# MoE expert weights: the low-part subtraction for down-projection units of the first run moved from the vector engine to GpSimd, with two ready counters

A Trainium2 kernel in raw Bass, reviewed for correctness before it was run.

## The reference

~~~python
import math
import jax, jax.numpy as jnp
from jax import lax
import numpy as np
D_MODEL = 1024
BATCH = 1
SEQ = 256
DEPTH = 2
GRID_W = 64
CTX_LEN = 256
DIFF_HEADS = D_MODEL // 256
DIFF_QK_DIM = 64
DIFF_V_DIM = 2 * DIFF_QK_DIM
DIFF_WIDTH = DIFF_HEADS * DIFF_V_DIM
GLA_HEADS = D_MODEL // 256
GLA_DK = 64
GLA_DV = 128
GLA_WIDTH = GLA_HEADS * GLA_DV
GLA_GATE_RANK = 16
GLA_GATE_NORMALIZER = 16.0
GLA_CHUNK = 64
MIX_WIDTH = DIFF_WIDTH + GLA_WIDTH
Q_BLOCK = 128
ROPE_THETA = 10000.0
D_FF = 2816
N_EXPERTS = 8
TOP_K = 2
N_DENSE = (DEPTH + 1) // 2
N_MOE = DEPTH // 2
N_MOD = 6
EPS = 1e-6
IN_SIZES = (2 * DIFF_HEADS * DIFF_QK_DIM, 2 * DIFF_HEADS * DIFF_QK_DIM, DIFF_WIDTH, GLA_HEADS * GLA_DK, GLA_HEADS * GLA_DK, GLA_WIDTH, GLA_WIDTH, 2 * GLA_GATE_RANK)
IN_OFFSETS = tuple(int(o) for o in np.cumsum(IN_SIZES)[:-1])
N_IN = int(sum(IN_SIZES))
kernel_name = 'hybrid_diffattn_gla_moe_dit_block'
def rms_norm(x, g):
    xf = x.astype(jnp.float32)
    y = xf * lax.rsqrt(jnp.mean(xf * xf, axis=-1, keepdims=True) + EPS)
    return (y * g.astype(jnp.float32)).astype(x.dtype)
def rope_tables(n_tokens, dtype):
    rows_n = n_tokens // GRID_W
    row = jnp.repeat(jnp.arange(rows_n), GRID_W).astype(jnp.float32)
    col = jnp.tile(jnp.arange(GRID_W), rows_n).astype(jnp.float32)
    n_freq = DIFF_QK_DIM // 4
    inv = ROPE_THETA ** (-jnp.arange(n_freq, dtype=jnp.float32) / n_freq)
    ang_r = row[:, None] * inv
    ang_c = col[:, None] * inv
    return (jnp.cos(ang_r).astype(dtype), jnp.sin(ang_r).astype(dtype),
            jnp.cos(ang_c).astype(dtype), jnp.sin(ang_c).astype(dtype))
def apply_rot(x, cos, sin):
    x1, x2 = jnp.split(x, 2, axis=-1)
    c = cos[None, :, None, :]
    s = sin[None, :, None, :]
    return jnp.concatenate([x1 * c - x2 * s, x1 * s + x2 * c], axis=-1)
def rope_2d(x, tabs):
    cr, sr, cc, sc = tabs
    half = x.shape[-1] // 2
    return jnp.concatenate([apply_rot(x[..., :half], cr, sr), apply_rot(x[..., half:], cc, sc)], axis=-1)
def diff_attn_core(q1, q2, k1, k2, v, lam):
    scale = DIFF_QK_DIM ** -0.5
    s1 = jnp.einsum('bqhd,bkhd->bhqk', q1, k1).astype(jnp.float32) * scale
    s2 = jnp.einsum('bqhd,bkhd->bhqk', q2, k2).astype(jnp.float32) * scale
    a = jax.nn.softmax(s1, axis=-1) - lam * jax.nn.softmax(s2, axis=-1)
    return jnp.einsum('bhqk,bkhe->bqhe', a.astype(v.dtype), v)
def diff_attn_blocked(q1, q2, k1, k2, v, lam):
    b, s, h, d = q1.shape
    nb = s // Q_BLOCK
    to_blocks = lambda q: q.reshape(b, nb, Q_BLOCK, h, d).transpose(1, 0, 2, 3, 4)
    o = lax.map(lambda qq: diff_attn_core(qq[0], qq[1], k1, k2, v, lam), (to_blocks(q1), to_blocks(q2)))
    return o.transpose(1, 0, 2, 3, 4).reshape(b, s, h, v.shape[-1])
def gla_chunked(q, k, v, glog, s0):
    b, s, h, dk = q.shape
    dv = v.shape[-1]
    C = GLA_CHUNK
    nc = s // C
    f32 = jnp.float32
    qc = q.reshape(b, nc, C, h, dk).astype(f32)
    kc = k.reshape(b, nc, C, h, dk).astype(f32)
    vc = v.reshape(b, nc, C, h, dv).astype(f32)
    g = jnp.cumsum(glog.reshape(b, nc, C, h, dk).astype(f32), axis=2)
    g_last = g[:, :, -1:]
    g_mid = g[:, :, C // 2 - 1:C // 2]
    att = jnp.einsum('bnihk,bnjhk->bnhij', qc * jnp.exp(g - g_mid), kc * jnp.exp(g_mid - g))
    att = jnp.where(jnp.tril(jnp.ones((C, C), dtype=bool)), att, 0.0)
    o_intra = jnp.einsum('bnhij,bnjhv->bnihv', att, vc)
    ds = jnp.einsum('bnjhk,bnjhv->bnhkv', kc * jnp.exp(g_last - g), vc)
    decay = jnp.exp(g_last[:, :, 0])
    def step(state, inp):
        dec, d_s = inp
        return dec[..., None] * state + d_s, state
    s_final, s_prev = lax.scan(step, s0.astype(f32), (jnp.moveaxis(decay, 1, 0), jnp.moveaxis(ds, 1, 0)))
    s_prev = jnp.moveaxis(s_prev, 0, 1)
    o_inter = jnp.einsum('bnihk,bnhkv->bnihv', qc * jnp.exp(g), s_prev)
    o = (o_intra + o_inter).reshape(b, s, h, dv).astype(v.dtype)
    return o, s_final
def gla_bidir(q, k, v, gl_f, gl_b, s0_f, s0_b):
    flip = lambda t: t[:, ::-1]
    o_f, s_f = gla_chunked(q, k, v, gl_f, s0_f)
    o_b, s_b = gla_chunked(flip(q), flip(k), flip(v), flip(gl_b), s0_b)
    return o_f + flip(o_b), s_f, s_b
def gla_gates(glr, gate_w2, gate_b):
    b, s = glr.shape[:2]
    z = jnp.einsum('bsdr,drk->bsdk', glr, gate_w2) + gate_b
    gl = (jax.nn.log_sigmoid(z.astype(jnp.float32)) / GLA_GATE_NORMALIZER).reshape(b, s, 2, GLA_HEADS, GLA_DK)
    return gl[:, :, 0], gl[:, :, 1]
def split_proj(p):
    b, s = p.shape[:2]
    dq, dk, dv, gq, gk, gv, gg, glr = jnp.split(p, IN_OFFSETS, axis=-1)
    dq = dq.reshape(b, s, DIFF_HEADS, 2, DIFF_QK_DIM)
    dk = dk.reshape(b, s, DIFF_HEADS, 2, DIFF_QK_DIM)
    dv = dv.reshape(b, s, DIFF_HEADS, DIFF_V_DIM)
    gq = gq.reshape(b, s, GLA_HEADS, GLA_DK) * (GLA_DK ** -0.5)
    gk = gk.reshape(b, s, GLA_HEADS, GLA_DK)
    gv = gv.reshape(b, s, GLA_HEADS, GLA_DV)
    glr = glr.reshape(b, s, 2, GLA_GATE_RANK)
    return dq[..., 0, :], dq[..., 1, :], dk[..., 0, :], dk[..., 1, :], dv, gq, gk, gv, gg, glr
def token_mixer(h_lat, h_ctx, w_in, gate_w2, gate_b, lam_vec, lam_init, subln_g, onorm_g, w_out, rope_tabs, with_ctx_out):
    f32 = jnp.float32
    lv = lam_vec.astype(f32)
    lam = jnp.exp(jnp.sum(lv[0] * lv[1])) - jnp.exp(jnp.sum(lv[2] * lv[3])) + lam_init
    q1l, q2l, k1l, k2l, vl, gql, gkl, gvl, ggl, glrl = split_proj(h_lat @ w_in)
    q1c, q2c, k1c, k2c, vc, gqc, gkc, gvc, ggc, glrc = split_proj(h_ctx @ w_in)
    q1l, q2l, k1l, k2l = (rope_2d(t, rope_tabs) for t in (q1l, q2l, k1l, k2l))
    k1a = jnp.concatenate([k1c, k1l], axis=1)
    k2a = jnp.concatenate([k2c, k2l], axis=1)
    va = jnp.concatenate([vc, vl], axis=1)
    od_lat = diff_attn_blocked(q1l, q2l, k1a, k2a, va, lam)
    gf_c, gb_c = gla_gates(glrc, gate_w2, gate_b)
    gf_l, gb_l = gla_gates(glrl, gate_w2, gate_b)
    s0 = jnp.zeros((h_ctx.shape[0], GLA_HEADS, GLA_DK, GLA_DV), f32)
    og_ctx, s_f, s_b = gla_bidir(gqc, gkc, gvc, gf_c, gb_c, s0, s0)
    og_lat, _, _ = gla_bidir(gql, gkl, gvl, gf_l, gb_l, s_f, s_b)
    def merge(o_diff, o_gla, g_out):
        b, s = o_diff.shape[:2]
        od = (rms_norm(o_diff, subln_g) * (1.0 - lam_init)).reshape(b, s, DIFF_WIDTH)
        og = rms_norm(o_gla, onorm_g).reshape(b, s, GLA_WIDTH) * jax.nn.silu(g_out)
        return jnp.concatenate([od, og], axis=-1) @ w_out
    y_lat = merge(od_lat, og_lat, ggl)
    y_ctx = None
    if with_ctx_out:
        od_ctx = diff_attn_core(q1c, q2c, k1c, k2c, vc, lam)
        y_ctx = merge(od_ctx, og_ctx, ggc)
    return y_lat, y_ctx
def swiglu(h, w1, w3, w2):
    return (jax.nn.silu(h @ w1) * (h @ w3)) @ w2
def moe_ffn(h, router, w1, w3, w2):
    shape = h.shape
    ht = h.reshape(-1, shape[-1])
    logits = (ht @ router).astype(jnp.float32)
    top_v, top_i = lax.top_k(logits, TOP_K)
    wts = jax.nn.softmax(top_v, axis=-1)
    combine = jnp.sum(jax.nn.one_hot(top_i, N_EXPERTS, dtype=jnp.float32) * wts[..., None], axis=1).astype(h.dtype)
    def expert_step(acc, p):
        e1, e3, e2, cw = p
        return acc + cw[:, None] * swiglu(ht, e1, e3, e2), None
    out, _ = lax.scan(expert_step, jnp.zeros_like(ht), (w1, w3, w2, combine.T))
    return out.reshape(shape)
def setup_inputs(seed: int = 0) -> dict:
    key = jax.random.key(seed)
    ks = jax.random.split(key, 24)
    f32 = jnp.float32
    nrm = lambda k, shape, s: jax.random.normal(k, shape, f32) * s
    gain = lambda k, shape: 1.0 + 0.02 * jax.random.normal(k, shape, f32)
    return {
        'x': nrm(ks[0], (BATCH, SEQ, D_MODEL), 1.0),
        'c': nrm(ks[1], (BATCH, D_MODEL), 1.0),
        'ctx': nrm(ks[2], (BATCH, CTX_LEN, D_MODEL), 1.0),
        'c_ctx': nrm(ks[3], (D_MODEL,), 1.0),
        'w_mod': nrm(ks[4], (DEPTH, D_MODEL, N_MOD * D_MODEL), 0.5 * D_MODEL ** -0.5),
        'b_mod': nrm(ks[5], (DEPTH, N_MOD * D_MODEL), 0.02),
        'g_pre_mix': gain(ks[6], (DEPTH, D_MODEL)),
        'g_post_mix': gain(ks[7], (DEPTH, D_MODEL)),
        'g_pre_ffn': gain(ks[8], (DEPTH, D_MODEL)),
        'g_post_ffn': gain(ks[9], (DEPTH, D_MODEL)),
        'w_in': nrm(ks[10], (DEPTH, D_MODEL, N_IN), D_MODEL ** -0.5),
        'gla_gate_w2': nrm(ks[11], (DEPTH, 2, GLA_GATE_RANK, GLA_HEADS * GLA_DK), GLA_GATE_RANK ** -0.5),
        'gla_gate_b': nrm(ks[12], (DEPTH, 2, GLA_HEADS * GLA_DK), 0.1),
        'diff_lambda': nrm(ks[13], (DEPTH, 4, DIFF_QK_DIM), 0.1),
        'diff_subln': gain(ks[14], (DEPTH, DIFF_V_DIM)),
        'gla_onorm': gain(ks[15], (DEPTH, GLA_DV)),
        'w_out': nrm(ks[16], (DEPTH, MIX_WIDTH, D_MODEL), MIX_WIDTH ** -0.5),
        'ffn_w1': nrm(ks[17], (N_DENSE, D_MODEL, D_FF), D_MODEL ** -0.5),
        'ffn_w3': nrm(ks[18], (N_DENSE, D_MODEL, D_FF), D_MODEL ** -0.5),
        'ffn_w2': nrm(ks[19], (N_DENSE, D_FF, D_MODEL), D_FF ** -0.5),
        'router': nrm(ks[20], (N_MOE, D_MODEL, N_EXPERTS), D_MODEL ** -0.5),
        'moe_w1': nrm(ks[21], (N_MOE, N_EXPERTS, D_MODEL, D_FF), D_MODEL ** -0.5),
        'moe_w3': nrm(ks[22], (N_MOE, N_EXPERTS, D_MODEL, D_FF), D_MODEL ** -0.5),
        'moe_w2': nrm(ks[23], (N_MOE, N_EXPERTS, D_FF, D_MODEL), D_FF ** -0.5),
    }
def reference(x, c, ctx, c_ctx, w_mod, b_mod, g_pre_mix, g_post_mix, g_pre_ffn, g_post_ffn, w_in, gla_gate_w2, gla_gate_b, diff_lambda, diff_subln, gla_onorm, w_out, ffn_w1, ffn_w3, ffn_w2, router, moe_w1, moe_w3, moe_w2):
    rope_tabs = rope_tables(x.shape[1], x.dtype)
    silu_c = jax.nn.silu(c)
    silu_cc = jax.nn.silu(c_ctx)
    xc = ctx
    for l in range(DEPTH):
        last = l == DEPTH - 1
        lam_init = 0.8 - 0.6 * math.exp(-0.3 * l)
        sh1, sc1, gt1, sh2, sc2, gt2 = (m[:, None] for m in jnp.split(silu_c @ w_mod[l] + b_mod[l], N_MOD, axis=-1))
        csh1, csc1, cgt1, csh2, csc2, cgt2 = jnp.split(silu_cc @ w_mod[l] + b_mod[l], N_MOD, axis=-1)
        h = rms_norm(x, g_pre_mix[l]) * (1.0 + sc1) + sh1
        hc = rms_norm(xc, g_pre_mix[l]) * (1.0 + csc1) + csh1
        y, yc = token_mixer(h, hc, w_in[l], gla_gate_w2[l], gla_gate_b[l], diff_lambda[l], lam_init,
                            diff_subln[l], gla_onorm[l], w_out[l], rope_tabs, not last)
        x = x + gt1 * rms_norm(y, g_post_mix[l])
        if not last:
            xc = xc + cgt1 * rms_norm(yc, g_post_mix[l])
        if l % 2 == 0:
            ffn = lambda t, i=l // 2: swiglu(t, ffn_w1[i], ffn_w3[i], ffn_w2[i])
        else:
            ffn = lambda t, i=l // 2: moe_ffn(t, router[i], moe_w1[i], moe_w3[i], moe_w2[i])
        h = rms_norm(x, g_pre_ffn[l]) * (1.0 + sc2) + sh2
        x = x + gt2 * rms_norm(ffn(h), g_post_ffn[l])
        if not last:
            hc = rms_norm(xc, g_pre_ffn[l]) * (1.0 + csc2) + csh2
            xc = xc + cgt2 * rms_norm(ffn(hc), g_post_ffn[l])
    return x
_drawn_inputs = setup_inputs
def setup_inputs(seed=0):
    import zlib
    import numpy as np
    out = dict(_drawn_inputs(seed))
    spreads = {}
    factors = {'g_pre_mix': 3.208,
     'g_post_mix': 4.336,
     'g_post_ffn': 5.976,
     'diff_lambda': 2.978,
     'diff_subln': 4.358,
     'gla_onorm': 3.93}
    for name, (base, spread) in spreads.items():
        noise = np.random.default_rng([zlib.crc32(name.encode()), seed]).standard_normal(out[name].shape)
        drawn = base * np.exp(spread * noise) if base else spread * noise
        out[name] = __import__('jax').numpy.asarray(drawn.astype(out[name].dtype))
    for name, factor in factors.items():
        out[name] = (out[name] * factor).astype(out[name].dtype)
    return out
~~~

## The kernel before

This version passed the check below.

Parts that the change does not touch are left out, as marked.

~~~python
import itertools
from contextlib import ExitStack
import concourse.bass as bass
from concourse import mybir
F32 = mybir.dt.float32
F32R = mybir.dt.float32r
I32 = mybir.dt.int32
ACT = mybir.ActivationFunctionType
ALU = mybir.AluOpType
X_AXIS = mybir.AxisListType.X
P = 128
D_MODEL, CTX, LAT, DEPTH = 1024, 256, 256, 2
T = CTX + LAT
TILES = T // P
KT = D_MODEL // P
HEADS, QK, VD = 4, 64, 128
WIDTH = HEADS * VD
RANK = 16
CHUNK = 64
D_FF = 2816
FT = D_FF // P
EXPERTS = 8
N_MOD = 6
GRID_W = 64
ROPE_THETA = 10000.0
EPS = 1e-6
LAM_INIT = (0.2, 0.35550906759096937)
UNIT = 2048
RING = 3
MOD_A = 2 * D_MODEL // 256
MOD_UNITS = N_MOD * D_MODEL // 256
IN_F, IN_K = 6, 6
OUT_UNITS = D_MODEL // 256
UP_UNITS, DOWN_UNITS = FT, FT // 2
FC = D_FF // 256
EXPERT_UNITS = 3 * FC
STAGES = (("mod_a", 0), ("in", 0), ("mod_b", 0), ("mod_a", 1), ("out", 0), ("up", 0), ("down", 0),
          ("in", 1), ("mod_b", 1), ("out", 1), ("moe", 1))
STAGE_UNITS = {"mod_a": MOD_A, "in": IN_F + IN_K, "mod_b": MOD_UNITS - MOD_A, "out": OUT_UNITS,
               "up": UP_UNITS, "down": DOWN_UNITS, "moe": EXPERTS * EXPERT_UNITS}
def unit_numbers():
    at, n = {}, 0
# ... lines 43 to 46 left out
U, N_UNITS = unit_numbers()
# ... lines 48 to 55 left out
SPLIT_AT = split_numbers()
C_IDENT, C_TRI, C_UPPER, C_ONES, C_PERM, C_IOTA = 0, 128, 384, 512, 640, 768
C_SELC, C_EPS, C_DESC, N_CONST = 1024, 1026, 1027, 1040
V_C, V_CC = 0, 8
V_LAYER, V_STRIDE = 16, 82
V_GPM, V_GPF, V_SUB, V_ON, V_BMOD, V_POST = 0, 8, 16, 17, 18, 66
N_COLS = V_LAYER + DEPTH * V_STRIDE + 4
def token_tiles(l, stage):
    return range(TILES) if l == 0 or stage == "mix" else range(CTX // P, TILES)
def mod_unit(l, j):
    return U["mod_a", l] + j if j < MOD_A else U["mod_b", l] + j - MOD_A
def mod_steps(units):
    steps = [[("mod",) + u] + ([("modx",) + units[n - 1]] if n else []) for n, u in enumerate(units)]
    return steps + [[("modx",) + units[-1]]]
def beside(l, stage):
    if (l, stage) == (1, "gla"):
        return {}
    units, step = {(0, "att"): ([(0, j) for j in range(MOD_A, MOD_UNITS)], 2),
                   (1, "att"): ([(1, j) for j in range(MOD_A, MOD_UNITS)], 1),
                   (0, "gla"): ([(1, j) for j in range(MOD_A)], 2)}[l, stage]
    return {n * step: here for n, here in enumerate(mod_steps(units))}
def first_query(l, f):
    return CTX if l == 1 and (f < 4 or f in (8, 9)) else 0
def token_pairs(l, u):
    return (1,) if l == 1 and u >= 4 else (0, 1)
def sides(l):
    return (0, 1) if l == 0 else (1,)
LAST_OF, MID_OF = (CHUNK - 1, 0), (CHUNK // 2 - 1, CHUNK // 2)
def chunk_order(d):
    n = CTX // CHUNK
    return list(range(2 * n)) if d == 0 else list(range(n))[::-1] + list(range(n, 2 * n))[::-1]
EXTRA = (2 * LAT - 1) // (P + 1)
PASSES_OF = EXPERTS + EXTRA
RUNS = (range(0, EXPERTS),) + tuple(range(p, p + 1) for p in range(EXPERTS, PASSES_OF))
RAW_RING, W_RING = 5, 4
def run_steps(passes):
    g0, g1 = passes[0] * FC, (passes[-1] + 1) * FC
    for g in range(g0, g1 + 2):
        yield g if g < g1 else None, g - 1 if g0 <= g - 1 < g1 else None, g - 2 if g0 <= g - 2 else None
def pass_units():
    out = []
    for passes in RUNS:
        for up, _, down in run_steps(passes):
            out += [("up", up, 0), ("up", up, 1)] if up is not None else []
            out += [("down", down)] if down is not None else []
    assert len(out) == PASSES_OF * EXPERT_UNITS
    return out
UNIT_LIST = pass_units()
UNIT_AT = {key: m for m, key in enumerate(UNIT_LIST)}
RUN_END = tuple((passes[-1] + 1) * EXPERT_UNITS for passes in RUNS)
def unit_of_expert(key):
    p, c = divmod(key[1], FC)
    return p, 2 * c + key[2] if key[0] == "up" else 2 * FC + c
SELECT_STEP, GATHER_STEP, SCATTER_STEP = 2, 7, 3
Z_AFTER, G_AFTER = 0, 2
def attn_items(l):
    return [(h, t) for t in token_tiles(l, "out") for h in range(HEADS)]
def gla_items(l):
    return [(h, t) for t in token_tiles(l, "out") for h in range(HEADS)]
def psum_jobs():
    out = []
    for l in range(DEPTH):
        if l == 0:
            out += [key for here in mod_steps([(0, j) for j in range(MOD_A)]) for key in here]
        out += [("T", l, "mix", k) for k in range(KT)]
        out += [("F", l, f) for f in range(2 * IN_F)]
        out += [("rope", l, b) for b in range(4)]
        out += [("glr", l)]
        for u in range(IN_K):
            out += [("K", l, u, g) for g in token_pairs(l, u)]
            out += [("Z", l, t) for t in range(TILES)] if u == Z_AFTER else []
            out += [("G", l, dp) for dp in range(4)] if u == G_AFTER else []
        n = len(attn_items(l))
        for i in range(n + 2):
            if i < n:
                out += [("S", l, i, 0), ("S", l, i, 1)]
            out += beside(l, "att").get(2 * i, [])
            if 1 <= i <= n:
# ... lines 134 to 138 left out
        for dp in range(4):
            out += [("DS", l, dp, 0), ("DS", l, dp, 1)]
        m = len(gla_items(l))
        for i in range(m + 1):
            if i < m:
# ... lines 144 to 156 left out
        else:
            out += [("H2", q) for q in range(4)] + [("LG",), ("POS",)]
    return {key: n for n, key in enumerate(out)}
JOBS = psum_jobs()
BANKS = 8
BASE = 16512
A_RAW, A_HI, A_LO = 0, 6144, 12288
A_X = 18432
A_ACTT = 22528
A_GATE = 30720
A_V, A_GV, A_GG, A_GQ, A_GK = 34816, 36864, 38912, 40960, 41984
A_GL, A_GT, A_OD, A_GLRT = 43008, 45056, 47104, 49152
A_CONST = 49664
A_COLS = A_CONST + N_CONST
A_WSM = A_COLS + N_COLS
A_GW2 = A_WSM + 576
A_AM = A_GW2
A_STAT = A_AM + 512
A_ROUTE = A_OD + 1024
A_AT, A_ATS, A_SIL = A_V, 46080, 48128
# ... lines 177 to 192 left out
RELEASE = release_points()
PASSES = ((0, 0), (0, 1), (1, 0))
HALVES = (slice(0, UNIT // 2), slice(UNIT // 2, UNIT))
def n_keys(t):
    return CTX if t < CTX // P else T
TURN_BANK, SCATTER_BANK = 2, 3
def build(nc, ctx, units, x_in, ctx_in, const_in, cols_in, wsm_in, gw2_in, lam_in, rope_in, out):
# ... lines 200 to 212 left out
    X = at("X", A_X, [P, TILES, D_MODEL])
# ... lines 214 to 231 left out
    GT = at("GT", A_GT, [P, 4, T])
# ... lines 233 to 289 left out
    row_max, neg_max, row_sum, row_inv = (at(n, stat_at[0] + 8 * i, [P, 2, 2]) for i, n in
                                          enumerate(("row_max", "neg_max", "row_sum", "row_inv")))
    stat_at[0] += 32
    neg_lam, lam_sum, lam_exp = stat("neg_lam", 2), stat("lam_sum", 4), stat("lam_exp", 4)
    decay = at("decay", stat_at[0], [P, 4, 8])
    stat_at[0] += 32
    psum = nc.alloc_psum_tensor("psum", [P, BANKS, 512], F32)
# ... lines 297 to 300 left out
    def sem(name):
        if name not in sems:
            sems[name] = nc.alloc_semaphore(name)
# ... lines 304 to 320 left out
    def wait_released(eng, n):
        while n >= 0 and n not in SPLIT_AT:
            n -= RING
        if n >= 0:
            kind, count = RELEASE[n]
            eng.wait_ge(filled if kind == "job" else sem("down_tiles"), count + 1)
    def x_added(stage, l, t):
        return sem(f"x_{stage}{l}_{t}")
    def esem(name):
        return sem(f"e_{name}")
    more_arrived = [sem(f"more_arrived{i}") for i in range(RAW_RING)]
    first_slot = U["moe", 1] % RING
    raw_places = [raw[:, (first_slot + i) % RING, :] for i in range(RING)] + [r[:, :] for r in raw_more]
    hi_places = [w_hi[:, (first_slot + i) % RING, :] for i in range(RING)] + [w_hi_more[:, :]]
    lo_places = [w_lo[:, (first_slot + i) % RING, :] for i in range(RING)] + [w_lo_more[:, :]]
    def raw_place(m):
        return raw_places[m % RAW_RING]
    def w_place(m):
        return hi_places[m % W_RING], lo_places[m % W_RING]
    def wait_used(eng, key):
        eng.wait_ge(esem("w_used"), UNIT_AT[key] + 1)
    def down_bank(p, h):
        return 4 + 2 * (p % 2) + h
    def select_place(p):
        return sel if p < EXPERTS else sel_more[p - EXPERTS]
    def run_valid(eng, k):
        eng.wait_ge(sem("tasks"), 1)
        return eng.value_load(task_i[0:1, k:k + 1], min_val=0, max_val=EXPERTS) > 0
    assert BASE + 4 * stat_at[0] <= nc.sbuf_usable_end, stat_at[0]
    weights, acts = (w_hi, w_lo), (act_hi, act_lo)
    y_mix_of, y_ffn_of, y_moe_of = (lambda t: y_mix[:, t, :]), (lambda t: y_ffn[:, t, :]), (lambda t: y_moe[:, t - 2, :])
    block = ctx.enter_context(nc.Block())
    @block.sync
    def _(sp):
        def load(slot, n):
            sp.dma_start(raw[:, slot, :], units[bass.ds(n, 1)].rearrange("a p n -> (a p) n")).then_inc(arrived[slot], 16)
        for n in range(RING):
            load(n, n)
        def wait_raw_free(n):
            if n in SPLIT_AT:
                sp.wait_ge(lo_ready, SPLIT_AT[n] + 1)
            else:
                sp.wait_ge(filled, RELEASE[n][1] + 1)
        first = U["moe", 1]
        for n in range(RING, first):
            wait_raw_free(n - RING)
            load(n % RING, n)
        def load_more(m, at_expert):
            p, place = unit_of_expert(UNIT_LIST[m])
            sp.dma_start(raw_place(m), units[bass.ds(at_expert(p) * EXPERT_UNITS + (first - EXPERT_UNITS + place), 1)].rearrange(
                "a p n -> (a p) n")).then_inc(more_arrived[m % RAW_RING], 16)
        def wait_split(m):
            sp.wait_ge(esem("w_ready"), m - RAW_RING + 1)
        for m in range(RING):
            wait_raw_free(first + m - RING)
            load_more(m, lambda p: EXPERTS - p)
        sp.wait_ge(filled, JOBS["MT", 1, KT - 1] + 1)
        load_more(RING, lambda p: EXPERTS - p)
        sp.wait_ge(filled, JOBS["T", 1, "ffn", KT - 1] + 1)
        load_more(RING + 1, lambda p: EXPERTS - p)
        for m in range(RAW_RING, RUN_END[0]):
            wait_split(m)
            load_more(m, lambda p: EXPERTS - p)
        def extra_loads(k):
            sp.wait_ge(sem("tasks"), 1)
            expert = sp.value_load(task_i[0:1, k:k + 1], min_val=0, max_val=EXPERTS)
            for m in range(RUN_END[k], RUN_END[k] + RAW_RING):
                wait_split(m)
                load_more(m, lambda p: expert)
            with sp.If(run_valid(sp, k)):
                for m in range(RUN_END[k] + RAW_RING, RUN_END[k + 1]):
                    wait_split(m)
                    load_more(m, lambda p: expert)
                if k + 1 < EXTRA:
                    extra_loads(k + 1)
            with sp.Else():
                for m in range(RUN_END[k], RUN_END[k] + RAW_RING):
                    sp.wait_ge(more_arrived[m % RAW_RING], 16 * (m // RAW_RING + 1))
        extra_loads(0)
        for t in token_tiles(1, "out"):
            sp.wait_ge(x_added("ffn", 1, t), 1)
        sp.dma_start(out[0].rearrange("(t p) d -> p t d", p=P), X[:, CTX // P:TILES, :]).then_inc(stored, 16)
        sp.wait_ge(stored, 16)
    @block.gpsimd
    def _(pool):
        def add(l, stage, y):
            for n, t in enumerate(token_tiles(l, "out")):
                if t % 2 == 0:
                    pool.wait_ge(sem(f"y_{stage}{l}"), n + 1)
                    pool.tensor_tensor(X[:, t, :], X[:, t, :], y(t), ALU.add).then_inc(x_added(stage, l, t), 1)
        pool.memset(Am[:, :, :, :], 0.0).then_inc(sem("zeros"), 1)
        pool.wait_ge(sem("zeros"), 1)
        pool.memset(glrT[32:33, :], 1.0).then_inc(sem("zeros"), 1)
        pool.wait_ge(sem("zeros"), 2)
        for l in range(DEPTH):
            if l == 1:
                pool.wait_ge(filled, JOBS["T", 1, "mix", 0] + 1)
            pool.dma_start(rope[:, :, :], rope_in).then_inc(rope_loaded, 16)
            pool.dma_start(gw2[:, :], gw2_in[l]).then_inc(gw2_loaded, 16)
            add(l, "mix", y_mix_of)
            if l == 0:
                add(0, "ffn", y_ffn_of)
        def select(p):
            chunk = 0 if p < EXPERTS else P
            done = esem("sel") if p < EXPERTS else esem("sel_more")
            for tt in range(2):
                pool.tensor_scalar(select_place(p)[:, tt, :], const[:, C_IOTA + chunk:C_IOTA + chunk + P], route[:, tt, 4, p:p + 1],
                                   route[:, tt, 3, p:p + 1], ALU.is_equal, ALU.mult).then_inc(done, 1)
        pool.wait_ge(sem("routed"), 1)
        select(0)
        for p in range(1, EXPERTS):
            pool.wait_ge(esem("selT"), p)
            select(p)
            if p == 1:
                pool.wait_ge(sem("tasks"), 1)
                for extra in range(EXPERTS, PASSES_OF):
                    select(extra)
        add(1, "ffn", y_moe_of)
    @block.scalar
    def _(act):
        split = [0]
        def split_upto(n):
            while split[0] <= min(n, U["moe", 1] - 1):
                i = split[0]
                split[0] += 1
                if i not in SPLIT_AT:
                    continue
                act.wait_ge(arrived[i % RING], 16 * (i // RING + 1))
                wait_released(act, i - RING)
                for part in HALVES:
                    act.activation(w_hi[:, i % RING, part], raw[:, i % RING, part], ACT.Copy).then_inc(hi_ready, 1)
        def copy_out(key, dst, src, scale=1.0):
            wait_filled(act, key)
            act.activation(dst, src, ACT.Copy, scale=scale).then_inc(emptied[JOBS[key] % BANKS], 1)
        act.dma_start(cols[:, :], cols_in).then_inc(cols_loaded, 16)
        act.dma_start(const[:, :], const_in).then_inc(const_loaded, 16)
        for i, src in enumerate((ctx_in, x_in)):
            act.dma_start(X[:, 2 * i:2 * i + 2, :],
                          src.rearrange("(t p) d -> p t d", p=P)).then_inc(x_loaded[i], 16)
        act.dma_start(wsm[:, :], wsm_in).then_inc(loaded, 16)
        act.dma_start(lam_in_sb[:, :, :, :, :].rearrange("p a b c d -> p (a b c d)"),
                      lam_in.to_broadcast([P, DEPTH * 4 * QK])).then_inc(loaded, 16)
        act.wait_ge(cols_loaded, 16)
        act.wait_ge(sem("c_zero"), 1)
        for i in range(2):
# ... lines 466 to 480 left out
        def mean_square(name, l, stage, tiles, src, junk, wait, some=None):
            done = sem(f"{name}_{stage}{l}")
            for n, t in enumerate(tiles):
                if some is not None and n not in some:
                    continue
                wait(n)
# ... lines 487 to 495 left out
        def halves(l, stage):
            return (0, 1) if l == 0 or stage == "mix" else (1,)
        def modulated(l, stage):
            w = 0 if stage == "mix" else 1
            act.wait_ge(sem(f"scale{l}"), 4 * (w + 1))
            for k in range(KT):
                key = ("T", l, stage, k)
                wait_filled(act, key)
                sides = halves(l, stage)
                if k >= RING and len(sides) == 2:
                    act.wait_ge(sem(f"act_lo_{stage}{l}"), k - RING + 1)
                for s in sides:
                    dst = h2T[:, k, :] if len(sides) == 1 else hf[:, k % RING, s * 256:(s + 1) * 256]
                    ins = act.activation(dst, bank(key)[:, s * 256:(s + 1) * 256], ACT.Identity,
                                         scale=modc[:, l, 3 * w + 1, k, s:s + 1], bias=modc[:, l, 3 * w, k, s:s + 1])
# ... lines 511 to 523 left out
        def gate_exps(l, dp):
            done = sem(f"gexp{l}")
            act.wait_ge(sem(f"gsub{l}"), 2 * dp + 2)
            lo = CTX if l == 1 else 0
            act.activation(gexp[:, 1, dp, lo:T], gexp[:, 0, dp, lo:T], ACT.Exp, scale=-1.0).then_inc(done, 1)
            act.activation(gexp[:, 2, dp, :], gexp[:, 2, dp, :], ACT.Exp).then_inc(done, 1)
            act.wait_ge(done, 4 + 3 * dp + 1)
            act.activation(gexp[:, 0, dp, lo:T], gexp[:, 0, dp, lo:T], ACT.Exp).then_inc(done, 1)
        def in_projection(l):
            act.wait_ge(loaded, 32)
# ... lines 534 to 611 left out
        def merged(l):
            act.wait_ge(sem("lam_ready"), 1)
            lo = token_tiles(l, "out")[0] * P
            for f in range(KT):
# ... lines 616 to 619 left out
                gain = sub_gain[:, l:l + 1] if f < 4 else cols[:, V_LAYER + l * V_STRIDE + V_ON:][:, 0:1]
                act.activation(hf[:, f % RING, lo:T], bank(key)[:, lo:T], ACT.Copy, scale=gain).then_inc(
                    emptied[JOBS[key] % BANKS], 1)
        def out_projection(l):
# ... lines 624 to 687 left out
        def high(m):
            if m >= len(UNIT_LIST):
                return
            if m >= W_RING:
                wait_used(act, UNIT_LIST[m - W_RING])
            act.wait_ge(more_arrived[m % RAW_RING], 16 * (m // RAW_RING + 1))
            act.activation(w_place(m)[0], raw_place(m), ACT.Copy).then_inc(esem("w_high"), 1)
        def columns_high(p):
            for n in range(2):
# ... lines 697 to 705 left out
        def output(p):
            wait_used(act, ("down", p * FC + FC - 1))
            if p:
                act.wait_ge(esem("scattered"), 4 * p)
# ... lines 710 to 717 left out
        def columns_turned(g):
            act.wait_ge(esem("turned"), g + 1)
            if g >= 2:
                wait_used(act, ("down", g - 2))
            act.activation(eT_hi[:, g % 2, :], psum[:, TURN_BANK, (g % 2) * 256:(g % 2 + 1) * 256],
                           ACT.Copy).then_inc(esem("eT_hi"), 1)
# ... lines 724 to 760 left out
    def _(dve):
# ... lines 762 to 814 left out
        def norm(l, stage, some=None):
            tiles = token_tiles(l, stage)
            for n, t in enumerate(tiles):
# ... lines 818 to 821 left out
                dve.tensor_scalar(xn[:, t, :], X[:, t, :], rstd[:, t:t + 1], None, ALU.mult).then_inc(
                    sem(f"xn_{stage}{l}"), 1)
        def low_parts(l, stage, lo):
            for k in range(KT):
                wait_copied(dve, ("MT", l, k) if stage == "out" else ("T", l, stage, k))
                dve.tensor_copy(act_hi[:, k, lo:T], hf[:, k % RING, lo:T]).then_inc(sem(f"act_hi_{stage}{l}"), 1)
                dve.wait_ge(sem(f"act_hi_{stage}{l}"), k + 1)
                dve.tensor_tensor(act_lo[:, k, lo:T], hf[:, k % RING, lo:T], act_hi[:, k, lo:T].bitcast(F32),
                                  ALU.subtract).then_inc(sem(f"act_lo_{stage}{l}"), 1)
        def in_projection(l):
            dve.wait_ge(sem(f"glr_hi{l}"), 1)
            dve.tensor_tensor(glr_lo[:, :, :], wsm[:, l * 256:(l + 1) * 256].rearrange("p (k n) -> p k n", n=32),
                              glr_hi[:, :, :].bitcast(F32), ALU.subtract).then_inc(sem(f"glr_lo{l}"), 1)
            split_upto(U["in", l] + IN_F + 1)
            rotate(l)
# ... lines 837 to 844 left out
            for t in range(TILES):
                wait_copied(dve, ("Z", l, t))
                dve.wait_ge(sem(f"gate_log{l}"), TILES + t + 1)
                dve.tensor_tensor(gl[:, t, :], gl[:, t, :], zabs[:, t, :], ALU.subtract).then_inc(sem(f"gl{l}"), 1)
            split_upto(U["mod_b", l] + 1)
            wait_filled(dve, ("K", l, IN_K - 1, 1))
            for dp in range(4):
# ... lines 852 to 856 left out
                dve.tensor_tensor(by_chunk(gexp[:, 0, dp, :])[:, lo:], g[:, lo:], at_chunk(MID_OF[d], lo),
                                  ALU.subtract).then_inc(sem(f"gsub{l}"), 1)
                dve.tensor_tensor(by_chunk(gexp[:, 2, dp, :]), at_chunk(LAST_OF[d], 0), g, ALU.subtract).then_inc(sem(f"gsub{l}"), 1)
        by_chunk = lambda a: a.rearrange("p (c n) -> p c n", n=CHUNK)
        def gate_products(l, dp):
# ... lines 862 to 881 left out
        def attention(l):
# ... lines 883 to 907 left out
            heads_normed(l, od, od_std, od_rstd, 1)
        def heads_normed(l, dst, s, r, count):
            t0 = token_tiles(l, "out")[0]
            dve.wait_ge(sem(f"head_std{l}"), count)
            link(dve.reciprocal(r[:, 4 * t0:16], s[:, 4 * t0:16]))
            part = dst[:, t0:TILES, :].rearrange("p t (h n) -> p (t h) n", n=P)
            dve.tensor_tensor(part, part, r[:, 4 * t0:16].unsqueeze(2).to_broadcast([P, 16 - 4 * t0, P]),
                              ALU.mult).then_inc(sem(f"merged{l}"), 1)
        def gla(l):
# ... lines 917 to 934 left out
            for i, (h, t) in enumerate(gla_items(l)):
# ... lines 936 to 943 left out
                elif i < 2:
                    wait_filled(dve, ("OG", 0, len(gla_items(0)) - 1))
                empties(dve.copy_predicated(Am[:, i % 2, :, :].rearrange("p d n -> p (d n)"), tri.bitcast(I32),
                                            bank(key)[:, 0:2 * P]), key)
            t0 = token_tiles(l, "out")[0]
            dve.wait_ge(sem(f"gg_silu{l}"), 1)
            wait_copied(dve, ("OG", l, len(gla_items(l)) - 1))
            link(dve.tensor_tensor(og[:, t0:TILES, :], og[:, t0:TILES, :], gg[:, t0:TILES, :], ALU.mult))
            heads_normed(l, og, og_std, og_rstd, 2)
# ... lines 953 to 966 left out
        def dense_ffn():
# ... lines 968 to 973 left out
            for f in range(FT):
                split_upto(U["down", 0] + (f + 1) // 2 + 1)
                dve.wait_ge(sem("ffn_hi"), f + 1)
                dve.tensor_tensor(ffn_lo[:, f % 2, :], ffnT[:, f, :], ffn_hi[:, f % 2, :].bitcast(F32),
                                  ALU.subtract).then_inc(sem("ffn_lo"), 1)
        for l in range(DEPTH):
            if l == 0:
                for n, here in enumerate(mod_steps([(0, j) for j in range(MOD_A)])):
                    for key in here:
                        mod_step(*key)
# ... lines 984 to 1002 left out
        for q in range(4):
# ... lines 1004 to 1006 left out
            empties(dve.tensor_tensor(h2_lo[:, q // 2, part], bank(key), h2_hi[:, q // 2, part].bitcast(F32),
                                      ALU.subtract), key)
        link(dve.memset(y_moe[:, :, :], 0.0))
        link(dve.memset(route[:, :, :, :], 0.0))
# ... lines 1011 to 1013 left out
        LOGIT, FIRST, SECOND, TAKEN, POSITION, WEIGHT = range(6)
        descending = const[:, C_DESC:C_DESC + EXPERTS].unsqueeze(1).to_broadcast([P, 2, EXPERTS])
        key = ("LG",)
        wait_filled(dve, key)
        empties(dve.tensor_copy(field(LOGIT), bank(key)[:, 0:2 * EXPERTS].rearrange("p (t e) -> p t e", t=2)), key)
        wait_copied(dve, key)
        for n, pick in enumerate((FIRST, SECOND)):
            link(dve.tensor_reduce(two(n), field(LOGIT), X_AXIS, ALU.max))
            link(dve.tensor_tensor(field(pick), field(LOGIT), wide(two(n)), ALU.is_equal))
            link(dve.tensor_tensor(field(pick), field(pick), descending, ALU.mult))
            link(dve.tensor_reduce(two(3), field(pick), X_AXIS, ALU.max))
            link(dve.tensor_tensor(field(pick), field(pick), wide(two(3)), ALU.is_equal))
            if n == 0:
                link(dve.scalar_tensor_tensor(field(LOGIT), field(FIRST), -3.0e38, field(LOGIT), ALU.mult, ALU.add))
        dve.tensor_tensor(two(2), two(1), two(0), ALU.subtract).then_inc(sem("top_gap"), 1)
        dve.tensor_tensor(field(TAKEN), field(FIRST), field(SECOND), ALU.add).then_inc(sem("taken"), 1)
        dve.wait_ge(sem("top_exp"), 1)
        link(dve.tensor_scalar(two(4), two(2), 1.0, None, ALU.add))
        link(dve.reciprocal(two(4), two(4)))
        link(dve.tensor_tensor(two(5), two(4), two(2), ALU.mult))
        link(dve.tensor_tensor(field(FIRST), field(FIRST), wide(two(4)), ALU.mult))
        link(dve.tensor_tensor(field(SECOND), field(SECOND), wide(two(5)), ALU.mult))
        link(dve.tensor_tensor(field(WEIGHT), field(FIRST), field(SECOND), ALU.add))
        key = ("POS",)
        wait_filled(dve, key)
        dve.tensor_copy(field(POSITION), bank(key)[:, 0:2 * EXPERTS].rearrange("p (t e) -> p t e", t=2))
        empties(dve.tensor_copy(rank[:, :], bank(key)[:, 2 * EXPERTS:3 * EXPERTS]), key)
        wait_copied(dve, key)
        dve.sem_inc(sem("routed"), 1)
        def low(m):
            if m >= len(UNIT_LIST):
                return
            dve.wait_ge(esem("w_high"), m + 1)
            hi, lo = w_place(m)
            dve.tensor_tensor(lo, raw_place(m), hi.bitcast(F32), ALU.subtract).then_inc(esem("w_ready"), 1)
        def columns_low(p):
            for n in range(2):
                dve.wait_ge(esem("xt_hi"), 2 * p + n + 1)
                dve.tensor_tensor(xt_lo[:, p % 2, 4 * n:4 * n + 4, :],
                                  psum[:, down_bank(p, n), :].rearrange("p (k n) -> p k n", n=P),
                                  xt_hi[:, p % 2, 4 * n:4 * n + 4, :].bitcast(F32), ALU.subtract).then_inc(esem("xt_lo"), 1)
        def output(p):
            for h in range(2):
                dve.wait_ge(esem("ey_hi"), 2 * p + h + 1)
                part = slice(h * 512, (h + 1) * 512)
                dve.tensor_tensor(ey_lo[:, part], psum[:, down_bank(p, h), :], ey_hi[:, part].bitcast(F32),
                                  ALU.subtract).then_inc(esem("ey_lo"), 1)
        def added(p, n, bank_of):
            tt, part = n // 2, slice((n % 2) * 512, (n % 2 + 1) * 512)
            dve.wait_ge(esem("scattered"), 4 * p + n + 1)
            if p >= EXPERTS:
                dve.wait_ge(sem("tasks"), 1)
            if p:
                dve.wait_ge(esem("added"), 4 * (p - 1) + n + 1)
            dve.scalar_tensor_tensor(y_moe[:, tt, part], psum[:, bank_of, :], route[:, tt, 5, p:p + 1], y_moe[:, tt, part],
                                     ALU.mult, ALU.add).then_inc(esem("added"), 1)
        def product(g):
            dve.wait_ge(esem("sil"), g + 1)
# ... lines 1072 to 1075 left out
        def columns_turned(g):
            dve.wait_ge(esem("eT_hi"), g + 1)
            dve.tensor_tensor(eT_lo[:, g % 2, :], psum[:, TURN_BANK, (g % 2) * 256:(g % 2 + 1) * 256],
                              eT_hi[:, g % 2, :].bitcast(F32), ALU.subtract).then_inc(esem("eT_lo"), 1)
        def run(r):
            for up, turned, down in run_steps(RUNS[r]):
                ahead = lambda key: UNIT_AT[key] + W_RING
                p, c = divmod(up, FC) if up is not None else (None, None)
                if up is not None:
                    low(ahead(("up", up, 0)))
                    if c == (2 if p < EXPERTS else 0) and p:
                        output(p - 1)
                    if p and SCATTER_STEP < c <= SCATTER_STEP + 4:
                        added(p - 1, c - SCATTER_STEP - 1, SCATTER_BANK)
                    low(ahead(("up", up, 1)))
                    product(up)
                if turned is not None:
                    columns_turned(turned)
                if down is not None:
                    low(ahead(("down", down)))
                if c == GATHER_STEP and p + 1 < PASSES_OF:
                    columns_low(p + 1)
                if p == 0 and c == 2:
                    ranked()
                if p == 0 and 3 <= c < 3 + EXTRA:
                    next_task(c - 3)
                if p == 0 and c == 3 + EXTRA:
                    dve.tensor_copy(task_i[:, :], task[:, :]).then_inc(sem("tasks"), 1)
        def ranked():
            link(dve.tensor_scalar(rank[:, :], rank[:, :], float(P), None, ALU.is_gt))
            link(dve.tensor_tensor(rank[:, :], rank[:, :], const[:, C_DESC:C_DESC + EXPERTS], ALU.mult))
        def next_task(k):
            link(dve.tensor_reduce(task[:, k:k + 1], rank[:, :], X_AXIS, ALU.max))
            link(dve.scalar_tensor_tensor(one[:, :], rank[:, :], task[:, k:k + 1], rank[:, :], ALU.is_equal, ALU.mult))
            link(dve.tensor_tensor(rank[:, :], rank[:, :], one[:, :], ALU.subtract))
            link(dve.tensor_scalar(one[:, :], one[:, :], 1.0, None, ALU.min))
            link(dve.tensor_tensor(picked[:, :, :, :], route[:, :, 3:6, 0:EXPERTS],
                                   one[:, :].unsqueeze(1).unsqueeze(1).to_broadcast([P, 2, 3, EXPERTS]), ALU.mult))
            link(dve.tensor_reduce(route[:, :, 3:6, EXPERTS + k:EXPERTS + k + 1], picked[:, :, :, :], X_AXIS, ALU.add))
        for m in range(W_RING):
            low(m)
        columns_low(0)
        run(0)
# ... lines 1119 to 1137 left out
    def _(pe):
# ... lines 1139 to 1175 left out
        def turn(l, stage):
            tiles = token_tiles(l, stage)
            pe.wait_ge(sem(f"xn_{stage}{l}"), len(tiles))
            for k in range(KT):
                key = ("T", l, stage, k)
# ... lines 1181 to 1392 left out
        for l in range(DEPTH):
            if l == 0:
                for n, here in enumerate(mod_steps([(0, j) for j in range(MOD_A)])):
                    if n == 1:
                        pe.wait_ge(const_loaded, 16)
# ... lines 1398 to 1428 left out
        for field_at, parts in ((0, ((upper, 0),)), (1, ((ones, 0), (upper, 1))), (2, ((ones, 0), (ones, 1)))):
            for n, (lhs, tt) in enumerate(parts):
                ins = pe.matmul(bank(key)[:, field_at * EXPERTS:(field_at + 1) * EXPERTS], lhs, route[:, tt, 3, 0:EXPERTS],
                                start=n == 0, stop=n == len(parts) - 1)
        ins.then_inc(filled, 1)
        wait_copied(pe, ("POS",))
        def gather(p):
# ... lines 1436 to 1438 left out
            else:
                pe.wait_ge(esem("sel_more"), 2 * (p - EXPERTS) + 2)
            if p >= 2:
                pe.wait_ge(esem("ey_lo"), 2 * (p - 1))
            if p >= 2:
                pe.wait_ge(esem("added"), 4 * (p - 1))
            for n in range(2):
                for k in range(4 * n, 4 * n + 4):
                    for i, (tt, src) in enumerate(itertools.product(range(2), (h2_hi, h2_lo))):
                        ins = pe.matmul(psum[:, down_bank(p, n), (k % 4) * P:(k % 4 + 1) * P],
                                        src[:, tt, k * P:(k + 1) * P], chosen[:, tt, :], start=i == 0, stop=i == 3)
                ins.then_inc(esem("gathered"), 1)
            for tt in range(2):
                ins = pe.transpose(psum[:, SCATTER_BANK, tt * P:(tt + 1) * P], chosen[:, tt, :].bitcast(F32), ident)
            ins.then_inc(esem("selT"), 1)
        def scatter(p, n, bank_of):
            tt, h = divmod(n, 2)
            pe.wait_ge(esem("ey_lo"), 2 * p + 2)
            pe.wait_ge(esem("selT_copy"), min(p + 2, PASSES_OF))
            before = 4 * p + (n if bank_of == SCATTER_BANK else 0)
            if before:
                pe.wait_ge(esem("added"), before)
            for i, src in enumerate((ey_hi, ey_lo)):
                ins = pe.matmul(psum[:, bank_of, :], selT[:, p % 2, tt, :], src[:, h * 512:(h + 1) * 512],
                                start=i == 0, stop=i == 1)
            ins.then_inc(esem("scattered"), 1)
        def unit_ready(key):
            pe.wait_ge(esem("w_ready"), UNIT_AT[key] + 1)
            return w_place(UNIT_AT[key])
        def up_chunk(g):
            p, c = divmod(g, FC)
            if c == 0:
                pe.wait_ge(esem("xt_lo"), 2 * p + 2)
            if g >= 2:
                pe.wait_ge(esem("act"), g - 1)
            for i in range(2):
                both = unit_ready(("up", g, i))
                for k in range(4 * i, 4 * i + 4):
                    ins = three(psum[:, g % 2, :], lambda a: (xt_hi, xt_lo)[a][:, p % 2, k, :],
                                lambda b: both[b][:, (k % 4) * 512:(k % 4 + 1) * 512], k == 0, k == KT - 1)
                ins.then_inc(esem("w_used"), 1)
        def turn_chunk(g):
            pe.wait_ge(esem("act"), g + 1)
            if g:
                pe.wait_ge(esem("eT_lo"), g)
            for j in range(2):
                ins = pe.transpose(psum[:, TURN_BANK, (g % 2) * 256 + j * P:(g % 2) * 256 + (j + 1) * P],
                                   e_act[:, g % 2, j * P:(j + 1) * P], ident)
            ins.then_inc(esem("turned"), 1)
        def down_chunk(g):
            p, c = divmod(g, FC)
            pe.wait_ge(esem("eT_lo"), g + 1)
            both = unit_ready(("down", g))
            for j in range(2):
                for h in range(2):
                    ins = three(psum[:, down_bank(p, h), :], lambda a: (eT_hi, eT_lo)[a][:, g % 2, j * P:(j + 1) * P],
                                lambda b: both[b][:, j * D_MODEL + h * 512:j * D_MODEL + (h + 1) * 512],
                                c == 0 and j == 0, c == FC - 1 and j == 1)
            ins.then_inc(esem("w_used"), 1)
        def run(r):
            for up, turned, down in run_steps(RUNS[r]):
                if up is not None:
                    up_chunk(up)
                if turned is not None:
                    turn_chunk(turned)
                if down is not None:
                    down_chunk(down)
                if up is not None:
                    p, c = divmod(up, FC)
                    if p and SCATTER_STEP <= c < SCATTER_STEP + 4:
                        scatter(p - 1, c - SCATTER_STEP, SCATTER_BANK)
                    if c == GATHER_STEP and p + 1 < PASSES_OF:
                        gather(p + 1)
        gather(0)
# ... lines 1513 to 1614 left out
def kernel(**inputs):
# ... lines 1616 to 1619 left out
    args = {k: nc.dram_tensor(k, x.shape, F32, kind="ExternalInput").ap() for k, x in arrays.items()}
    out = nc.dram_tensor("out", (1, LAT, D_MODEL), F32, kind="ExternalOutput").ap()
# ... lines 1622 to 1626 left out
~~~

## The change

The vector engine makes the low part of every expert weight unit while it also carries the products, turned columns and scatter sums. The change gives the low part of each down-projection unit of the eight regular passes to GpSimd, which has little to do in that phase. A table `READY` maps each unit to the semaphore and count that announce it, and the loader and the tensor engine both wait through that table. Units of the extra passes stay on the vector engine.

~~~diff
--- before.py
+++ after.py
@@ -102,8 +102,19 @@
     return out
 UNIT_LIST = pass_units()
 UNIT_AT = {key: m for m, key in enumerate(UNIT_LIST)}
 RUN_END = tuple((passes[-1] + 1) * EXPERT_UNITS for passes in RUNS)
+def ready_counts():
+    at, dve, pool = {}, 0, 0
+    for m, key in enumerate(UNIT_LIST):
+        if key[0] == "down" and m < RUN_END[0]:
+            pool += 1
+            at[m] = ("w_ready_pool", pool)
+        else:
+            dve += 1
+            at[m] = ("w_ready", dve)
+    return at
+READY = ready_counts()
 def unit_of_expert(key):
     p, c = divmod(key[1], FC)
     return p, 2 * c + key[2] if key[0] == "up" else 2 * FC + c
 SELECT_STEP, GATHER_STEP, SCATTER_STEP = 2, 7, 3
@@ -369,9 +380,10 @@
             p, place = unit_of_expert(UNIT_LIST[m])
             sp.dma_start(raw_place(m), units[bass.ds(at_expert(p) * EXPERT_UNITS + (first - EXPERT_UNITS + place), 1)].rearrange(
                 "a p n -> (a p) n")).then_inc(more_arrived[m % RAW_RING], 16)
         def wait_split(m):
-            sp.wait_ge(esem("w_ready"), m - RAW_RING + 1)
+            name, count = READY[m - RAW_RING]
+            sp.wait_ge(esem(name), count)
         for m in range(RING):
             wait_raw_free(first + m - RING)
             load_more(m, lambda p: EXPERTS - p)
         sp.wait_ge(filled, JOBS["MT", 1, KT - 1] + 1)
@@ -427,15 +439,27 @@
                 pool.tensor_scalar(select_place(p)[:, tt, :], const[:, C_IOTA + chunk:C_IOTA + chunk + P], route[:, tt, 4, p:p + 1],
                                    route[:, tt, 3, p:p + 1], ALU.is_equal, ALU.mult).then_inc(done, 1)
         pool.wait_ge(sem("routed"), 1)
         select(0)
+        def low(g):
+            m = UNIT_AT["down", g]
+            pool.wait_ge(esem("w_high"), m + 1)
+            hi, lo = w_place(m)
+            pool.tensor_tensor(lo, raw_place(m), hi.bitcast(F32), ALU.subtract).then_inc(esem("w_ready_pool"), 1)
+        def lows(p):
+            for g in range(p * FC, (p + 1) * FC):
+                low(g)
         for p in range(1, EXPERTS):
+            if p > 1:
+                lows(p - 2)
             pool.wait_ge(esem("selT"), p)
             select(p)
             if p == 1:
                 pool.wait_ge(sem("tasks"), 1)
                 for extra in range(EXPERTS, PASSES_OF):
                     select(extra)
+        lows(EXPERTS - 2)
+        lows(EXPERTS - 1)
         add(1, "ffn", y_moe_of)
     @block.scalar
     def _(act):
         split = [0]
@@ -1040,9 +1064,9 @@
         empties(dve.tensor_copy(rank[:, :], bank(key)[:, 2 * EXPERTS:3 * EXPERTS]), key)
         wait_copied(dve, key)
         dve.sem_inc(sem("routed"), 1)
         def low(m):
-            if m >= len(UNIT_LIST):
+            if m >= len(UNIT_LIST) or READY[m][0] != "w_ready":
                 return
             dve.wait_ge(esem("w_high"), m + 1)
             hi, lo = w_place(m)
             dve.tensor_tensor(lo, raw_place(m), hi.bitcast(F32), ALU.subtract).then_inc(esem("w_ready"), 1)
@@ -1462,9 +1486,10 @@
                 ins = pe.matmul(psum[:, bank_of, :], selT[:, p % 2, tt, :], src[:, h * 512:(h + 1) * 512],
                                 start=i == 0, stop=i == 1)
             ins.then_inc(esem("scattered"), 1)
         def unit_ready(key):
-            pe.wait_ge(esem("w_ready"), UNIT_AT[key] + 1)
+            name, count = READY[UNIT_AT[key]]
+            pe.wait_ge(esem(name), count)
             return w_place(UNIT_AT[key])
         def up_chunk(g):
             p, c = divmod(g, FC)
             if c == 0:
~~~

## The check

The check is the build for the chip, then a run in the instruction-level simulator with its race detector on. The run must end, and the outputs must be finite and agree with the reference within bounds. The ways it can end:

A. it passes
B. a data race: two accesses to the same memory (SBUF, PSUM or DRAM) that nothing orders, a PSUM bank conflict among them
C. a semaphore race: a wait that different increments can meet, or an increment or clear that is not ordered with a wait and can change what the wait sees
D. deadlock or hang: instructions wait on each other for ever, whether the build finds the cycle, the simulator stops, or the run times out
E. NaN or inf turns up in an output or on the way
F. wrong values: finite, but they differ from the reference by more than the check allows
G. a read of memory that was never written or still holds another tile's data, or an access out of bounds
H. the build refuses the kernel: no space, an operand or instruction that the hardware rules do not allow, or a check of the builder such as low-precision accumulation
I. the chip stops the program with an error

## The review, before the run

**Constants.** `FC` = 11, `EXTRA` = 511 // 129 = 3, `RUN_END[0]` = 8 * 33 = 264. `run_steps` gives step 2 as up 2, turned 1, down 0. `UNIT_LIST` therefore starts with units 0 to 5 as ups 0 to 2, and unit 6 is `("down", 0)`. `READY[6]` is `("w_ready_pool", 1)`.

**Counts.** `ready_counts` walks `UNIT_LIST` in order. GpSimd calls `low(g)` for g = 0 to 87 in ascending order: `lows(0)` to `lows(5)` inside the loop, then `lows(6)` and `lows(7)`. That makes 88 increments against a highest wait of 88. The DVE skips exactly the units that `READY` assigns to GpSimd, so `w_ready` also matches. Each semaphore has one incrementing engine, so no wait can be met by the wrong increment.

**Buffers.** GpSimd writes `lo` only after `w_high` reaches m + 1. ACT's `high(m)` has by then waited for `w_used` of unit m - 4, so the PE has finished with the old slot. A raw slot is refilled only after `wait_split`, which now follows the engine that really read it. All operands are in SBUF, so GpSimd's lack of PSUM access does not matter. It is the same fp32 subtract with the same `bitcast(F32)`, so numerics raise no new concern.

**GpSimd program order, the least trusted place.** The sequence after routing is:
1. `select(0)`.
2. At p = 1, `if p > 1` skips `lows`. The engine waits `selT` >= 1 (from `gather(0)`), runs `select(1)`, then reaches `pool.wait_ge(sem("tasks"), 1)`.
3. Only at p = 2 does it reach `lows(0)`, which produces the first `w_ready_pool`.

So the first down unit is not ready until `tasks` is 1. In the visible code `tasks` is raised in the DVE's `run`, at `if p == 0 and c == 3 + EXTRA`, which is c = 6 of pass 0.

**Can the DVE reach c = 6?** The PE at step 2 runs `up_chunk(2)`, `turn_chunk(1)`, then `down_chunk(0)`. The last calls `unit_ready(("down", 0))` and waits `w_ready_pool` >= 1. The PE executes in order, so `up_chunk(3)` cannot start.

Late in its own step 2 the DVE calls `low(ahead(("down", 0)))`, which is `low(10)`. Unit 10 is `("up", 4, 0)`, still the DVE's, and it waits `w_high` >= 11. ACT's `high(10)` first does `wait_used` on unit 6, that is `w_used` >= 7. Unit 6 is `("down", 0)`, which the PE has not used. The DVE stops there, before even `ranked()`. Without that stop, `product(3)` would wait for `sil` >= 4, which depends on `up_chunk(3)`.

The cycle is:
- GpSimd waits `tasks` from the DVE.
- The DVE waits `w_high` from ACT.
- ACT waits `w_used` from the PE.
- The PE waits `w_ready_pool` from GpSimd.

The loader joins it: the load of unit 11 waits on `READY[6]`.

The old code had the same `tasks` wait on GpSimd, harmlessly. GpSimd then owed the tensor engine only `select` results, and `select(1)` precedes the wait.

**Later passes.** `lows(1)` comes after `select(2)`, which waits `selT` >= 2 from `gather(1)` at step 7. Pass 1's first down chunk is at step 13, so that order would work. `select(p)` comes after `lows(p - 2)`, in time for `gather(p)` at c = 7 of pass p - 1. Only pass 0 breaks, because its down units are needed from step 2 and `tasks` comes at step 6.

**Could something else fail earlier?** Everything before the MoE run is untouched. The units before the stall are all ups on the old DVE path, with `w_ready` counts 1 to 6 unchanged. No new memory access by GpSimd happens before the stall.

Chances: A 2%, B 1%, C 1%, D 94%, E 0.5%, F 0.5%, G 0.5%, H 0.5%, I 0%.

Forecast: D.

## The result

The version deadlocked.

~~~text
DeadlockException: Deadlock detected!
simulate(): machine quiescent with 44 timeline(s) still parked — deadlock:
  core 0 I-15161: parked on DeviceAcquire { device: Engine { engine: PE, component: WAIT_STAGE }, role: OTHER, parts: DeviceParts { mask: 65535, mode: 0 } }
  core 0 I-15161: parked on SemWait { wait: SyncWait { sync_type: semaphore, id: 129, ant_name: Some("e_w_ready_pool"), wait_mode: sem_ge_imm, wait_value: Some(1), wait_reg: None }, receive_overhead_ns: 29 }
  core 0 I-15162: parked on DeviceAcquire { device: Engine { engine: PE, component: WAIT_STAGE }, role: OTHER, parts: DeviceParts { mask: 65535, mode: 0 } }
  core 0 I-15163: parked on DeviceAcquire { device: Engine { engine: PE, component: WAIT_STAGE }, role: OTHER, parts: DeviceParts { mask: 65535, mode: 0 } }
  core 0 I-15164: parked on DeviceAcquire { device: Engine { engine: PE, component: WAIT_STAGE }, role: OTHER, parts: DeviceParts { mask: 65535, mode: 0 } }
  core 0 I-15165: parked on DeviceAcquire { device: Engine { engine: PE, component: WAIT_STAGE }, role: OTHER, parts: DeviceParts { mask: 65535, mode: 0 } }
  core 0 I-15166: parked on DeviceAcquire { device: Engine { engine: PE, component: WAIT_STAGE }, role: OTHER, parts: DeviceParts { mask: 65535, mode: 0 } }
  core 0 I-15167: parked on DeviceAcquire { device: Engine { engine: PE, component: WAIT_STAGE }, role: OTHER, parts: DeviceParts { mask: 65535, mode: 0 } }
  core 0 I-15168: parked on DeviceAcquire { device: Engine { engine: PE, component: WAIT_STAGE }, role: OTHER, parts: DeviceParts { mask: 65535, mode: 0 } }
  core 0 I-1816: parked on SemWait { wait: SyncWait { sync_type: semaphore, id: 130, ant_name: Some("tasks"), wait_mode: sem_ge_imm, wait_value: Some(1), wait_reg: None }, receive_overhead_ns: 35 }
  core 0 I-1817: parked on DeviceAcquire { device: Engine { engine: Pool, component: WAIT_STAGE }, role: OTHER, parts: DeviceParts { mask: 65535, mode: 0 } }
  core 0 I-1818: parked on DeviceAcquire { device: Engine { engine: Pool, component: WAIT_STAGE }, role: OTHER, parts: DeviceParts { mask: 65535, mode: 0 } }
  core 0 I-1819: parked on DeviceAcquire { device: Engine { engine: Pool, component: WAIT_STAGE }, role: OTHER, parts: Devic
~~~

## The repair

A later version passed the same check. Against the failing version:

~~~diff
--- before.py
+++ after.py
@@ -443,27 +443,25 @@
         def low(g):
             m = UNIT_AT["down", g]
             pool.wait_ge(esem("w_high"), m + 1)
             hi, lo = w_place(m)
             pool.tensor_tensor(lo, raw_place(m), hi.bitcast(F32), ALU.subtract).then_inc(esem("w_ready_pool"), 1)
         def lows(p):
             for g in range(p * FC, (p + 1) * FC):
                 low(g)
         for p in range(1, EXPERTS):
-            if p > 1:
-                lows(p - 2)
             pool.wait_ge(esem("selT"), p)
             select(p)
+            lows(p - 1)
             if p == 1:
                 pool.wait_ge(sem("tasks"), 1)
                 for extra in range(EXPERTS, PASSES_OF):
                     select(extra)
-        lows(EXPERTS - 2)
         lows(EXPERTS - 1)
         add(1, "ffn", y_moe_of)
     @block.scalar
     def _(act):
         split = [0]
         def split_upto(n):
             while split[0] <= min(n, U["moe", 1] - 1):
                 i = split[0]
                 split[0] += 1
~~~

## Which parts matter

Each of these was run through the same check:

- only the part of the repair at lines 452 to 456 (from `if p > 1:`) of the failing version: failed with a data race ("RaceCondition: Single-core race (core 0) / WRITE(w_lo_51) without proper synchronization with prior op READ(w_lo_51) which is PE instruction #8433, but this WRITE is only synchronized with PE instructions through #8417. / Prior Instruction I-18956 :  PE Matmult out=[dt.float32@psum_set:[[4096, 128], [1, 512]]] in=[dt.float32r@w_lo_51_set+4096:[[6144, 128], [1, 512]], dt.float32r@xt_hi_96_set+1024:[[2048, 128], [1, 128]]] start_tensor_calc=False stop_tensor_calc=False tile_size=(128, 128) tile_position=(0, 0) ")
- only the part of the repair at lines 460 to 460 (from `lows(EXPERTS - 2)`) of the failing version: deadlocked, as before

## Why

**The fault.** GpSimd now makes the low part that the tensor engine needs in step 2 of pass 0. In its program, that work stands behind a wait for a value the vector engine makes only in step 6.

GpSimd's order in the failing version is `select(0)`, then trip p = 1, then trip p = 2. At p = 1, `if p > 1:` skips `lows(p - 2)`. The engine passes the `selT` wait, runs `select(1)`, and comes to `pool.wait_ge(sem("tasks"), 1)`. `lows(0)`, with the first increment of `w_ready_pool`, stands at the head of trip p = 2, behind that wait.

`tasks` is raised on the vector engine under `if p == 0 and c == 3 + EXTRA`. `EXTRA` is 511 // 129 = 3, so this is c = 6.

On the tensor engine, step 2 of `run_steps` gives up 2, turned 1, down 0. `down_chunk(0)` calls `unit_ready(("down", 0))`. Steps 0 to 2 list units 0 to 5 as ups and unit 6 as `("down", 0)`, so `READY[6]` is `("w_ready_pool", 1)`. `up_chunk(3)` stands behind that wait.

On the vector engine, step 2 comes to `low(ahead(("down", 0)))`, which is `low(10)`. Unit 10 is `("up", 4, 0)`, so it is not skipped, and it waits for `w_high` >= 11. `high(10)` on the scalar engine first waits until unit 6 is used, which `down_chunk(0)` would signal. The copy that raises `tasks` comes four steps later.

The cycle is GpSimd on the vector engine, the vector engine on the scalar engine, the scalar engine on the tensor engine, and the tensor engine on GpSimd. The tool prints two of its waits: `e_w_ready_pool` at value 1 on PE, and `tasks` at value 1 with Pool instructions queued behind it. The text is cut, so the stops of the vector and scalar engines come from the code alone. The scalar engine's call order for `high` is in lines left out.

**The repair.** `lows(p - 1)` now follows `select(p)` and stands before the `tasks` wait. `lows(0)` needs only `w_high`, so pass 0 can run on to c = 6 and `tasks` is raised. `select(1)` still comes before it, in time for `gather(1)` at step 7. `select(2)` comes after `lows(0)`, but `gather(2)` is only at step 18. This reorders real work and so cures the cycle.

Deleting `lows(EXPERTS - 2)` follows from that move, because trip p = 7 of the loop now runs `lows(6)`. The runs of parts settle the two roles. The deletion alone leaves `lows(0)` behind the wait, and it deadlocked as before.

The move alone got past the deadlock and failed with a race on `w_lo_51`. There `lows(6)` runs twice. The second time its `w_high` waits are already met, so nothing holds its writes off places that now carry later units. `("down", g)` is unit 3g + 6 for g up to 85. When the first `lows(6)` has finished g = 76, which is unit 234, the repeat starts again at unit 204, place 0. Unit 232, `("up", 78, 0)`, uses the same place.

The race text fits: the PE read pairs `w_lo` with `xt_hi`, which is how `up_chunk` reads. The part of the text shown does not name the writing instruction, so that it is the repeat follows from comparing this run with the full repair.

The `READY` table, the skip in the vector engine's `low`, and the changed waits of the loader and the tensor engine are unchanged in the passing version.

## On a chip

A chip would hang as well, by the code: each engine waits at a semaphore that only another stopped engine would raise. The Trainium skill's page "Debugging Trainium Hangs" lists an unsatisfiable set of semaphore waits as a cause of kernel hangs, and the run would end at the execution timeout. No chip run is shown.

## The review in hindsight

The review found the fault and chose the right letter. The deciding step was reading GpSimd's program in order: "Only at p = 2 does it reach `lows(0)`, which produces the first `w_ready_pool`." It then set c = 6 for `tasks` against step 2 for the first down unit, and closed the loop through `low(10)` and `w_used` >= 7. The two waits the tool prints, `e_w_ready_pool` at 1 and `tasks` at 1, are two of the four it named.

It also saw why the older code lived with the same wait: GpSimd then had nothing behind that wait that the tensor engine needed before `tasks`. Its claim that only pass 0 breaks is not contradicted by the repair, which in GpSimd's program order moves only `lows(0)`, ahead of the `tasks` wait and the extra selects, and leaves `lows(1)` to `lows(7)` in their places. No real flaw is visible.

## What to carry to other kernels

When work moves to another engine, write out that engine's whole program order and find every wait that now stands in front of the moved work. For each such wait, find the step at which it is raised and compare it with the step at which the moved result is first needed. Matching increment totals do not show this: here 88 increments met 88, and the first one was unreachable. When a call moves within a loop, check the calls after the loop as well, since running one block twice turned the deadlock into a data race.
